# A change to a kernel

A Trainium2 kernel in Tile. Each change is traced through the code before it is run; then its result is given, and at the end why.

## The inputs

From the reference program:

~~~python
D_MODEL = 1024
BATCH = 1
SEQ = 1024
DEPTH = 2
MIX_WIDTH = D_MODEL
MLA_WIDTH = D_MODEL // 2
SSM_WIDTH = MIX_WIDTH - MLA_WIDTH
V_HEAD = 64
N_HEADS = MLA_WIDTH // V_HEAD
QK_NOPE = 64
QK_ROPE = 32
Q_LORA = D_MODEL // 4
KV_LORA = D_MODEL // 8
ROPE_BASE = 10000.0
Q_BLOCK = 128
ATTN_SCALE = 1.0 / math.sqrt(QK_NOPE + QK_ROPE)
SSM_CH = 16
SSM_GROUPS = SSM_WIDTH // SSM_CH
SSM_STATE = 64
STEP_MIN = 0.001
STEP_MAX = 0.1
OFF_KV = Q_LORA
OFF_KR = OFF_KV + KV_LORA
OFF_SSM = OFF_KR + QK_ROPE
IN_WIDTH = OFF_SSM + SSM_WIDTH
N_EXPERT_GROUPS = 4
EXPERTS_PER_GROUP = 8
N_EXPERTS = N_EXPERT_GROUPS * EXPERTS_PER_GROUP
TOP_K = 2
D_EXPERT = D_MODEL // 4
DISPATCH_BLOCK = 128
PLE_DIM = 256
EPS = 1e-6
kernel_name = "hymba_mla_s5_hiermoe_ple"
~~~

The reference program's inputs, by name, type and shape:

~~~text
x: float32 [1, 1024, 1024]
p: float32 [2, 1, 1024, 256]
positions: int32 [1, 1024]
g_mix_norm: float32 [2, 1024]
w_in: float32 [2, 1024, 928]
g_q_lat: float32 [2, 256]
w_q_up: float32 [2, 256, 768]
g_kv_lat: float32 [2, 128]
w_kv_up: float32 [2, 128, 1024]
ssm_a_re: float32 [2, 32, 64]
ssm_a_im: float32 [2, 32, 64]
ssm_b_re: float32 [2, 32, 64, 16]
ssm_b_im: float32 [2, 32, 64, 16]
ssm_c_re: float32 [2, 32, 16, 64]
ssm_c_im: float32 [2, 32, 16, 64]
ssm_d: float32 [2, 32, 16]
ssm_log_step: float32 [2, 32]
w_glu: float32 [2, 512, 512]
b_glu: float32 [2, 512]
g_attn_out: float32 [2, 512]
g_ssm_out: float32 [2, 512]
w_out: float32 [2, 1024, 1024]
g_moe_norm: float32 [2, 1024]
w_group_router: float32 [2, 1024, 4]
b_group_router: float32 [2, 4]
w_expert_router: float32 [2, 1024, 32]
b_expert_router: float32 [2, 32]
w_exp_gate: float32 [2, 32, 1024, 256]
w_exp_up: float32 [2, 32, 1024, 256]
w_exp_down: float32 [2, 32, 256, 1024]
g_ple_norm: float32 [2, 1024]
w_ple_gate: float32 [2, 1024, 1024]
w_ple_proj: float32 [2, 256, 1024]
g_final: float32 [1024]
~~~

## The kernel

This version passes the check below. Parts that the changes do not touch are left out, as marked.

~~~python
import math
from contextlib import ExitStack
import numpy as np
import concourse.bass as bass
import concourse.tile as tile
from concourse import mybir
from concourse.bass import ds
from concourse.masks import make_identity
F32 = mybir.dt.float32
F32R = mybir.dt.float32r
BF = mybir.dt.bfloat16
I32 = mybir.dt.int32
AF = mybir.ActivationFunctionType
OP = mybir.AluOpType
AX = mybir.AxisListType
PSUM = bass.MemoryType.PSUM
DRAM = bass.MemoryType.DRAM
D = 1024
S = 1024
NL = 2
NT = 8
H = 8
EPS = 1e-6
INW = 928
NG, NCH, NST = 32, 16, 64
NE, DE = 32, 256
NX = 3
NA = 6
NR = (14, 15)
SB = 1
NOV = 16
NS, E0 = 5, 8
NCOL = NE + NX + NOV
PD = 256
SCALE = 1.0 / math.sqrt(96.0)
TWO_PI_HI = 6.28125
TWO_PI_MID = float(np.float32(np.float16(2 * math.pi - TWO_PI_HI)))
TWO_PI_LO = 2 * math.pi - TWO_PI_HI - TWO_PI_MID
MAGIC = 12582912.0
def body(ctx, tc, io, out, dbg=None):
    nc = tc.nc
    V, A, G, T = nc.vector, nc.scalar, nc.gpsimd, nc.tensor
    dma = nc.sync.dma_start
    stop = dbg.get("stop") if dbg else None
    def r(ap):
        return ap.bitcast(F32)
    def pool(name, bufs, side, **kw):
        return tc.alloc_tile_pool(name=name, bufs=bufs, side=side, reuse_waits="tile", **kw)
    def bcast_row(ap, n):
        return bass.AP(tensor=ap.tensor, offset=ap.offset, ap=[[0, 128], [1, n]])
    const = ctx.enter_context(tc.tile_pool(name="const", bufs=1, side="left"))
    dram = ctx.enter_context(tc.tile_pool(name="dram", bufs=1, space=DRAM))
    st = ctx.enter_context(tc.tile_pool(name="st", bufs=4, side="left"))
    junk = ctx.enter_context(tc.tile_pool(name="junk", bufs=1, side="left"))
    ps = ctx.enter_context(tc.tile_pool(name="ps", bufs=2, space=PSUM))
    def big():
        return ps.tile([128, 1024], F32, name="big", tag="big")
    def trp():
        return ps.tile([128, 512], F32, name="trp", tag="trp")
    def accp():
        return ps.tile([128, 512], F32, name="accp", tag="accp")
    def dump(name, ap):
        if dbg is not None and name in dbg:
            dma(dbg[name], ap)
    hmid = [dram.tile([S, D], F32, name=f"hmid{l}") for l in range(NL)]
    hnext = dram.tile([S, D], F32, name="hnext")
    y2 = [dram.tile([2 * S, D], F32, name=f"y2{l}") for l in range(NL)]
    ysd = dram.tile([S, 512], F32, name="ysd")
    ppd = dram.tile([S, D], F32, name="ppd")
    btd = [dram.tile([128, NG, 128], F32, name=f"btd{l}") for l in range(NL)]
    cmd = [dram.tile([128, NG, 128], F32, name=f"cmd{l}") for l in range(NL)]
    ttd = [dram.tile([128, NG, 128], F32, name=f"ttd{l}") for l in range(NL)]
    kd = [dram.tile([8, 128, 128], F32, name=f"kd{l}") for l in range(NL)]
    cosd = [dram.tile([128, NG // 2, 128], F32, name=f"cosd{l}") for l in range(NL)]
    sind = [dram.tile([2, 128, NG // 2, 128], F32, name=f"sind{l}") for l in range(NL)]
    tview = lambda d: d.rearrange("(p t) c -> p t c", t=NT)
    ident = const.tile([128, 128], F32)
    make_identity(nc, ident)
    identb = const.tile([128, 128], BF)
    V.tensor_copy(identb, ident)
    nhalf = const.tile([128, 8], F32)
    V.memset(nhalf, -0.5)
    maskb = const.tile([128, 128], BF)
    trib = const.tile([128, 128], BF)
    onesb = const.tile([128, 128], BF)
    V.memset(onesb, 1.0)
    iota128 = const.tile([128, 128], F32)
    pcol = const.tile([128, 1], F32)
    sg = const.tile([128, 1], F32)
    code = const.tile([128, 2, NT], F32)
    desc4 = const.tile([128, 4], F32)
    desc32 = const.tile([128, 32], F32)
    edyn = const.tile([128, NE], F32)
    epos = const.tile([128, NE], F32)
    thr7 = const.tile([128, 7], F32)
    iov = const.tile([128, NX + NOV], F32)
    mask16 = const.tile([128, 16], F32)
    fold = const.tile([128, 64], F32)
    qtab = const.tile([128, S], F32)
    ktab = const.tile([128, NT, 64], F32)
    def iota(t_, pattern, base, cm):
        G.iota(t_, pattern, base=base, channel_multiplier=cm, allow_small_or_imprecise_dtypes=True)
# ... lines 103 to 114 left out
    V.tensor_scalar(trib, iota128, pcol, None, op0=OP.is_gt)
# ... lines 116 to 119 left out
    def rsqrt(dst, src, scale, bias):
        n = src.shape[1]
        m = st.tile([128, n], F32, name="rsq_m")
        G.tensor_scalar(m, src, scale, bias, op0=OP.mult, op1=OP.add)
        G.tensor_tensor(dst, m, nhalf[:, :n], OP.pow)
    def rms_col(src, n, name, scale=None, dst=None):
        ss = st.tile([128, 1], F32, name=name + "ss")
        jk = junk.tile([128, n], BF, name="junk", tag="junk")
        A.activation(jk, src, AF.Square, accum_out=ss)
        rs = dst if dst is not None else st.tile([128, 1], F32, name=name + "rs")
        rsqrt(rs, ss, scale if scale else 1.0 / n, EPS)
        return rs
    def split(Hd, Ld, src):
        A.activation(Hd, src, AF.Copy)
        V.tensor_tensor(Ld, src, r(Hd), OP.subtract)
    def wsplit(Hd, Ld, raw, g):
        if g is None:
            A.activation(Hd, raw, AF.Copy)
            V.tensor_tensor(Ld, raw, r(Hd), OP.subtract)
        else:
            A.activation(Hd, raw, AF.Copy, scale=g)
            V.scalar_tensor_tensor(Ld, raw, g, r(Hd), op0=OP.mult, op1=OP.subtract)
    def load_raw(stage, src, n, bufs=2):
        raw = stage.tile([128, n], F32, name="wraw", bufs=bufs)
        dma(raw, src)
        return raw
    def load_split(w, raw, g):
        wsplit(w[:, 0], w[:, 1], raw, g)
        return w
    def load_wide(wpool, stage, src, n, gcol, name, k0=0, k1=None, tiles=None, bufs=2):
        tiles = [] if tiles is None else tiles
        for k in range(k0, k1 or src.shape[0] // 128):
            raw = load_raw(stage, src[128 * k:128 * k + 128], n, bufs)
            tiles.append(load_split(wpool.tile([128, 2, n], F32R, name=f"{name}{k}", bufs=1), raw, gcol(k)))
        return tiles
    def transpose_split(xt, src, nk):
        for k4 in range(0, nk, 4):
            n = min(4, nk - k4)
            tp = trp()
            for k in range(n):
                T.transpose(tp[:, 128 * k:128 * k + 128], src[:, 128 * (k4 + k):128 * (k4 + k) + 128], ident)
            fl = lambda x: x.rearrange("p k c -> p (k c)")
            split(fl(xt[:, 0, k4:k4 + n]), fl(xt[:, 1, k4:k4 + n]), tp[:, 0:128 * n])
    def mm3(dst, xt, w, nk, c0, c1):
        for k in range(nk):
            xh, xl = xt[:, 0, k], xt[:, 1, k]
            wh, wl = w[k][:, 0, c0:c1], w[k][:, 1, c0:c1]
            T.matmul(dst, xh, wh, start=(k == 0), stop=False)
            T.matmul(dst, xh, wl, start=False, stop=False)
            T.matmul(dst, xl, wh, start=False, stop=(k == nk - 1))
    def step(gen, n=1):
        for _ in range(n):
            try:
                next(gen)
            except StopIteration:
                return False
        return True
    def drain(gen):
        while True:
            try:
                next(gen)
            except StopIteration as e:
                return e.value
    def reduce_angle(p, ang, n, name="ang_k"):
        k = p.tile([128, n], F32, name=name)
        V.tensor_scalar(k, ang, 1.0 / (2 * math.pi), MAGIC, op0=OP.mult, op1=OP.add)
        V.tensor_scalar(k, k, -MAGIC, None, op0=OP.add)
        for c in (TWO_PI_HI, TWO_PI_MID, TWO_PI_LO):
            V.scalar_tensor_tensor(ang, k, -c, ang, op0=OP.mult, op1=OP.add)
        V.tensor_scalar(ang, ang, math.pi, -math.pi, op0=OP.min, op1=OP.max)
    def sincos(p, ang, n):
        s = p.tile([128, n], F32, name="sc_s")
        c = p.tile([128, n], F32, name="sc_c")
        A.activation(s, ang, AF.Sin)
        V.scalar_tensor_tensor(c, ang, -1.0, ang, op0=OP.mult, op1=OP.max)
        V.tensor_scalar(c, c, -1.0, math.pi / 2, op0=OP.mult, op1=OP.add)
        A.activation(c, c, AF.Sin)
        return s, c
    gcols = []
    def gains(l):
        raw = st.tile([35, 128], F32, name="graw", bufs=1)
        pos = 0
        for nm, n in (("g_mix_norm", 8), ("g_q_lat", 2), ("g_kv_lat", 1), ("g_attn_out", 4),
                      ("g_ssm_out", 4), ("g_moe_norm", 8), ("g_ple_norm", 8)):
            dma(raw[pos:pos + n], io[nm][l].rearrange("(k p) -> k p", p=128))
            pos += n
        tp = trp()
        T.transpose(tp[:, 0:35], raw, ident[0:35, 0:35])
        gc = const.tile([128, 35], F32, name=f"gc{l}")
        V.tensor_copy(gc, tp[:, 0:35])
        gcols.append(gc)
    decay = const.tile([128, NL * NG], F32, name="decay")
    def rope_gen(side):
        rp = pool("rope", 1, side)
        colc = rp.tile([128, 128], F32, name="colc")
        cold = rp.tile([128, 128], F32, name="cold")
# ... lines 216 to 225 left out
        fcol = rp.tile([128, 2], F32, name="fcol")
        V.tensor_copy(fcol, tp[:, 0:256:128])
        tab = rp.tile([128, S], F32, name="tab")
        for q in range(2):
            cs_ = slice(512 * q, 512 * q + 512)
            ang = rp.tile([128, 512], F32, name="ang")
            posi = rp.tile([128, 512], I32, name="posi")
# ... lines 233 to 249 left out
    def cmul(eng, p, dr, di, ar, ai, br, bi, shape, name, eng2=None, tags=None):
        e2 = eng2 or eng
        tg = tags or (name + "x", name + ("y" if eng2 else "x"))
        t = p.tile([128] + shape, F32, name=tg[0])
        eng.tensor_tensor(dr, ar, br, OP.mult)
        eng.tensor_tensor(t, ai, bi, OP.mult)
        eng.tensor_tensor(dr, dr, t, OP.subtract)
        t2 = p.tile([128] + shape, F32, name=tg[1])
        e2.tensor_tensor(di, ar, bi, OP.mult)
        e2.tensor_tensor(t2, ai, br, OP.mult)
        e2.tensor_tensor(di, di, t2, OP.add)
    def s5_setup(l, side):
        LG = NG
        HG = LG // 2
        adma = nc.scalar.dma_start
        sp = pool("s5a", 1, side)
        par = sp.tile([128, 8, LG], F32, name="par")
        pai = sp.tile([128, 8, LG], F32, name="pai")
        Fr = sp.tile([128, 8, LG], F32, name="Fr")
        Fi = sp.tile([128, 8, LG], F32, name="Fi")
        bs1 = sp.tile([128, LG, NCH], F32, name="bs1")
        bs2 = sp.tile([128, LG, NCH], F32, name="bs2")
        cs1 = sp.tile([128, LG, NCH], F32, name="cs1")
        cs2 = sp.tile([128, LG, NCH], F32, name="cs2")
        dv = sp.tile([128, LG // 4, NCH], F32, name="dv")
        zt = sp.tile([16, 112], F32, name="zt")
        wc = sp.tile([128, 14, HG], F32, name="wc")
        s1 = pool("s5p", 1, side)
        nv = iter(range(100))
        def sv():
            return s1.tile([128, LG], F32, name=f"sv{next(nv)}")
        raw = s1.tile([LG, 4, NST], F32, name="lraw")
# ... lines 282 to 286 left out
        craw = s1.tile([128, 4, 128], F32, name="craw")
        adma(craw[:, :, 0:64], io["ssm_c_re"][l].rearrange("(b g) h p -> (g h) b p", b=4))
        adma(craw[:, :, 64:128], io["ssm_c_im"][l].rearrange("(b g) h p -> (g h) b p", b=4))
        braw = s1.tile([LG, 2, NST * NCH], F32, name="braw")
# ... lines 291 to 320 left out
        A.activation(gh(cs1), tp, AF.Copy, scale=sg)
# ... lines 322 to 347 left out
        pdr = s1.tile([128, 8, LG], F32, name="pdr")
        pdi = s1.tile([128, 8, LG], F32, name="pdi")
# ... lines 350 to 362 left out
        pr, pi = cs, sn
# ... lines 364 to 376 left out
        elo = sb.tile([128, 2, HG, 16], F32, name="elo", bufs=1)
        ehi = sb.tile([128, 2, HG, 8], F32, name="ehi", bufs=1)
# ... lines 379 to 388 left out
        def table(gb):
# ... lines 390 to 392 left out
            bl = sb.tile([128, 4, 8, NCH], F32, name="bl")
            t1 = sb.tile([128, 4, 8, NCH], F32, name="blt")
# ... lines 395 to 397 left out
            cm = sb.tile([128, 4, 9, NCH], F32, name="cm9")
            t2 = sb.tile([128, 4, 8, NCH], F32, name="cmt")
# ... lines 400 to 407 left out
            bt = sb.tile([128, 4, 128], F32, name="btc")
# ... lines 409 to 416 left out
            ks = sb.tile([128, 128], F32, name="ks")
# ... lines 418 to 421 left out
        def rotation(q):
# ... lines 423 to 426 left out
            er = sb.tile(sh, F32, name="bl")
            ei = sb.tile(sh, F32, name="cmt")
            cmul(V, sb, er, ei, hb(0), hb(1), lb(0), lb(1), [4, 8, 16], "", eng2=G, tags=("blt", "cm9"))
            en = sb.tile(sh, F32, name="btc")
# ... lines 431 to 446 left out
    class P1:
        def __init__(self, l, hin):
            self.l, self.hin, self.x = l, hin, {}
        def a(self, t, pool_, bufs):
            ht = pool_.tile([128, D], F32, name="ht", bufs=bufs)
            dma(ht, self.hin[:, t, :])
            rs = rms_col(ht, D, "h")
            V.tensor_scalar(ht, ht, rs, None, op0=OP.mult)
            self.x[t] = ht
        def b(self, t, pool_):
            xt = pool_.tile([128, 2, 8, 128], F32R, name="xt", bufs=2)
            transpose_split(xt, self.x[t], 8)
            self.x[t] = xt
        def mm(self, t, w):
            pz = big()
            mm3(pz[:, 0:416], self.x[t], w, 8, 0, 416)
            mm3(pz[:, 512:1024], self.x[t], w, 8, 416, INW)
            self.x[t] = pz
        def c(self, t, p1, zu):
            pz = self.x[t]
            zl = p1.tile([128, 416], F32, name="zl")
            A.activation(zl, pz[:, 0:416], AF.Copy)
            V.tensor_copy(zu[:, :, t, :], pz[:, 512:1024].rearrange("p (g h) -> p g h", h=NCH))
            self.x[t] = zl
        def d(self, t, p1):
# ... lines 472 to 474 left out
            zs = p1.tile([128, 512], F32, name="zs")
            V.tensor_scalar(zs[:, 0:256], zl[:, 0:256], rq, None, op0=OP.mult)
            V.tensor_scalar(zs[:, 256:384], zl[:, 256:384], rk, None, op0=OP.mult)
            ka = p1.tile([128, 32], F32, name="ka")
            kb = p1.tile([128, 32], F32, name="kb")
# ... lines 480 to 485 left out
        def e(self, t, lat, kk0):
            zs = self.x.pop(t)
            tp = trp()
            for k in range(4):
                T.transpose(tp[:, 128 * k:128 * k + 128], zs[:, 128 * k:128 * k + 128], ident)
            split(lat[:, 0, :, t::8], lat[:, 1, :, t::8], tp[:, 0:384].rearrange("p (k c) -> p k c", c=128))
            split(kk0[64:128, 0, t::8], kk0[64:128, 1, t::8], tp[64:128, 384:512])
    def first_pools(side):
        kp = pool("kka", 1, side)
        return kp, kp.tile([128, 2, S], F32R, name="kk0"), pool("win", 1, side)
    nxt = None
    hsrc = io["x"][0]
    for l in range(NL):
        hrows_in = hsrc
        hin = tview(hsrc)
        X, Y = ("left", "right") if l % 2 == 0 else ("right", "left")
        zup = pool("zu", 1, X)
        zu = zup.tile([128, NG, NT, NCH], F32, name="zu")
        latp = pool("lat", 1, X)
        lat = latp.tile([128, 2, 3, S], F32R, name="lat")
# ... lines 506 to 541 left out
        wq = p2a.tile([128, 2, 2, 8, 128], F32R, name="wq")
        wk = p2a.tile([128, 2, 2, 512], F32R, name="wk")
# ... lines 544 to 548 left out
        for j in range(2):
            raw = p1.tile([128, 512], F32, name="wraw")
# ... lines 551 to 557 left out
        vt = p2.tile([128, NT, 512], F32, name="vt")
        oo = p2.tile([128, NT, 512], F32, name="oo")
        kk = [kk0] + [p2.tile([128, 2, S], F32R, name=f"kk{i}") for i in (1, 2)]
# ... lines 561 to 563 left out
        qh, rv, pts = {}, {}, {}
        def v_proj(i):
            pv = accp()
            cs_ = slice(128 * i, 128 * i + 128)
            T.matmul(pv, lat[:, 0, 2, cs_], wk[:, 0, 1], start=True, stop=False)
            T.matmul(pv, lat[:, 0, 2, cs_], wk[:, 1, 1], start=False, stop=False)
            T.matmul(pv, lat[:, 1, 2, cs_], wk[:, 0, 1], start=False, stop=True)
            V.tensor_copy(vt[:, i, :], pv)
        def k_proj(j, c):
            cc = slice(512 * c, 512 * c + 512)
            pk = accp()
            T.matmul(pk, wk[:, 0, 0, 128 * j:128 * j + 128], lat[:, 0, 2, cc], start=True, stop=False)
            T.matmul(pk, wk[:, 0, 0, 128 * j:128 * j + 128], lat[:, 1, 2, cc], start=False, stop=False)
            T.matmul(pk, wk[:, 1, 0, 128 * j:128 * j + 128], lat[:, 0, 2, cc], start=False, stop=True)
            for hh in range(2):
                kt = kk[(2 * j + hh) % 3]
                src = pk[64 * hh:64 * hh + 64]
                A.activation(kt[0:64, 0, cc], src, AF.Copy)
                V.tensor_tensor(kt[0:64, 1, cc], src, r(kt[0:64, 0, cc]), OP.subtract)
        def q_proj(h, c):
            cc = slice(512 * c, 512 * c + 512)
            if c == 0:
                qh[h] = p2.tile([128, 2, S], F32R, name="qq", bufs=2)
            pq = accp()
            for k in range(2):
                T.matmul(pq, wq[:, 0, k, h], lat[:, 0, k, cc], start=(k == 0), stop=False)
                T.matmul(pq, wq[:, 0, k, h], lat[:, 1, k, cc], start=False, stop=False)
                T.matmul(pq, wq[:, 1, k, h], lat[:, 0, k, cc], start=False, stop=(k == 1))
            qf = p2.tile([128, 512], F32, name="qf")
            V.tensor_tensor(qf, pq, qtab[:, cc], OP.mult)
            split(qh[h][:, 0, cc], qh[h][:, 1, cc], qf)
        sps, prs = {}, {}
        def s_mm(h, i):
# ... lines 597 to 607 left out
            if i == 0:
                rv[h] = p2.tile([128, NT], F32, name="rinv", bufs=2)
            mx = st.tile([128, 1], F32, name="mx")
            V.reduce_max(mx, sp_[:, 0:n], AX.X, negate=True)
            pr_ = p2.tile([128, S], F32, name="pr", bufs=2)
            A.activation(pr_[:, 0:n], sp_[:, 0:n], AF.Exp, bias=mx, accum_out=rv[h][:, i:i + 1])
            prs[h, i] = pr_
        def t_mm(h, i):
            if i % 2 == 0:
                pts[h, i // 2] = p2.tile([128, 8, 256], F32, name="pt", bufs=2)
# ... lines 618 to 629 left out
        def pv_mm(h, ic):
# ... lines 631 to 640 left out
            ot = p2.tile([128, 256], F32, name="ot", bufs=2)
# ... lines 642 to 649 left out
        def attn_norm(ymp, t):
            ra = rms_col(oo[:, t, :], 512, "a")
            ats[t] = ymp.tile([128, 512], F32, name=f"at{t}")
            V.tensor_scalar(ats[t], oo[:, t, :], ra, None, op0=OP.mult)
        def glu_gen(l, ymp, p4a):
            yms = [ymp.tile([128, 512], F32, name=f"ym{t}") for t in range(NT)]
            xts = {}
            wg = [p4a.tile([128, 2, 512], F32R, name=f"wglu{k}", bufs=1) for k in range(4)]
            raws = []
            for k2 in range(2):
                raw = p4a.tile([128, 2, 512], F32, name="wraw")
                dma(raw, io["w_glu"][l].rearrange("(k p) c -> p k c", p=128)[:, 2 * k2:2 * k2 + 2])
                raws += [raw[:, 0], raw[:, 1]]
            bglu = p4a.tile([128, 512], F32, name="bglu", bufs=1)
# ... lines 664 to 672 left out
            def tr(t):
                xts[t] = p4a.tile([128, 2, 4, 128], F32R, name="yT")
                transpose_split(xts[t], yms[t], 4)
            tr(0)
            yield
            for t in range(NT):
# ... lines 679 to 682 left out
                th = p4a.tile([128, 512], F32, name="th")
# ... lines 684 to 690 left out
        zq = p2.tile([128, 128], F32, name="zq")
        V.memset(zq, 0.0)
        f4 = lambda x: x.rearrange("p g c -> p (g c)")
        def s5_gen():
            for gb in range(8):
                gs = slice(4 * gb, 4 * gb + 4)
                tl = {}
                for nm in ("bt", "cm", "tt", "cos", "sin"):
                    tl[nm] = p3.tile([128, 4, 128], F32, name="s5" + nm, bufs=1 if nm in ("cm", "tt") else 2)
# ... lines 700 to 709 left out
                u = p3.tile([128, 4, 128], F32, name="u", bufs=1)
# ... lines 711 to 715 left out
                va = p3.tile([128, 4, 128], F32, name="va", bufs=1)
                vb = p3.tile([128, 4, 128], F32, name="vb", bufs=1)
# ... lines 718 to 726 left out
                xa = p3.tile([128, 4, 128], F32, name="xa", bufs=1)
                xb = p3.tile([128, 4, 128], F32, name="vb", bufs=1)
# ... lines 729 to 738 left out
                yo = p3.tile([128, NT, 4, NCH], F32, name="va", bufs=1)
# ... lines 740 to 754 left out
        for n, (h, i) in enumerate(steps):
# ... lines 756 to 786 left out
            if (h, i) == (H - 1, 2):
                for k in range(2):
                    wout.append(load_split(woA.tile([128, 2, D], F32R, name=f"wout{k}"), raws[k], gc[:, 11 + k:12 + k]))
# ... lines 790 to 799 left out
        ewA = pool("ewA", NA, Y)
        ew = Experts(nc, io, l, ewA, NR[l])
        woB = pool("woB", 1, Y)
        wtiles = [woB.tile([128, 2, D], F32R, name=f"wo{k}") for k in range(6)]
        order = [2, 3, 4, 5, 1, 0]
        raws = []
        for k in (2, 4, 6):
            raw = ewA.tile([128, 2, D], F32, name="w8")
            dma(raw, io["w_out"][l].rearrange("(k p) c -> p k c", p=128)[:, k:k + 2])
            raws += [raw[:, 0], raw[:, 1]]
        for k in range(2, 8):
            wout.append(load_split(wtiles[order[k - 2]], raws[k - 2], gc[:, 11 + k:12 + k]))
            if k in (3, 5):
                step(glu)
        yms = drain(glu)
        w = wout
        p4a.release()
        p4 = pool("p4", 2, X)
        rsm = lgp.tile([128, NT], F32, name="rsm")
        brt = lgp.tile([128, 36], F32, name="brt")
        gmo = lgp.tile([128, 8], F32, name="gmo")
# ... lines 821 to 824 left out
        wrt = p4.tile([128, 8, 36], F32, name="wrt", bufs=1)
        for nm, c0, c1 in (("w_group_router", 0, 4), ("w_expert_router", 4, 36)):
            for h_ in range(2):
                dma(wrt[:, 4 * h_:4 * h_ + 4, c0:c1], io[nm][l].rearrange("(h p k) c -> h p k c", h=2, k=4)[h_])
        hrow = hmid[l].rearrange("(t p) c -> p t c", p=128)
        xts, hts = {}, {}
        mc = Moe(tc, io, l, gmo, rsm, hmid[l], y2[l], lgp, p4, ew, locals_=dict(
            ident=ident, trib=trib, onesb=onesb, iota128=iota128, code=code, desc4=desc4, desc32=desc32,
            thr7=thr7, iov=iov, edyn=edyn, epos=epos), trp=trp, accp=accp, big=big)
        def p4_b(t):
            ht = p4.tile([128, D], F32, name="ht", bufs=4)
            dma(ht, hrows_in[128 * t:128 * t + 128, :])
            hts[t] = ht
        def p4_c(t):
            xt2 = p4.tile([128, 2, 8, 128], F32R, name="xt")
            transpose_split(xt2[:, :, 0:4], ats[t], 4)
            transpose_split(xt2[:, :, 4:8], yms[t], 4)
            xts[t] = xt2
        def p4_d(t):
            ht = hts[t]
            po = big()
            for c0 in (0, 512):
                mm3(po[:, c0:c0 + 512], xts[t], w, 8, c0, c0 + 512)
                V.tensor_tensor(ht[:, c0:c0 + 512], ht[:, c0:c0 + 512], po[:, c0:c0 + 512], OP.add)
            del xts[t]
            dma(hrow[:, t, :], ht)
            rms_col(ht, D, "m", dst=rsm[:, t:t + 1])
        def p4_e(t):
            ht = hts.pop(t)
            xnt = p4.tile([128, 8, 128], F32, name="xnt")
            pl = accp()
            for k4 in (0, 4):
                tp = trp()
                for k in range(4):
                    T.transpose(tp[:, 128 * k:128 * k + 128], ht[:, 128 * k4 + k:128 * k4 + 512:4], ident)
                A.activation(xnt[:, k4:k4 + 4].rearrange("p k c -> p (k c)"), tp, AF.Copy)
                for k in range(k4, k4 + 4):
                    T.matmul(pl[:, 0:36], xnt[:, k], wrt[:, k], start=(k == 0), stop=(k == 7))
            lg = p4.tile([128, 36], F32, name="lg")
            V.scalar_tensor_tensor(lg, pl[:, 0:36], rsm[:, t:t + 1], brt, op0=OP.mult, op1=OP.add)
            mc.choose(t, lg)
        p4_b(0)
        p4_b(1)
        p4_c(0)
        V.tensor_tensor(wrt, wrt, gmo[:, :, None].to_broadcast([128, 8, 36]), OP.mult)
        for t in range(NT):
# ... lines 871 to 877 left out
            if t in (2, 3):
                ew.prefetch(t - 2, E0 + t - 2)
        woB.release()
        p4_e(NT - 1)
        p4.release()
        ymp.release()
        woA.release()
        ewB = pool("ewB", NR[l] - NA, Y)
        ew.add(ewB)
        rt = pool("rt", 1, X)
        mo = pool("mo", 2, X)
        rtb = pool("rtb", 1, X)
        mc.__dict__.update(rt=rt, mo=mo, rtb=rtb)
        pin = tview(io["p"][l, 0])
        pts = {}
        def pproj(wpj, t):
            pt = pts.pop(t, None)
            if pt is None:
                pt = mo.tile([128, PD], F32, name="sl")
                dma(pt, pin[:, t, :])
            pT = mo.tile([128, 4, 2, 128], F32R, name="xgT")[:, 0:2]
            transpose_split(pT, pt, 2)
            pp = big()
            for c0 in (0, 512):
                mm3(pp[:, c0:c0 + 512], pT, wpj, 2, c0, c0 + 512)
            pe = mo.tile([128, D], F32, name="yo")
            A.activation(pe, pp, AF.Copy)
            dma(tview(ppd)[:, t, :], pe)
        wpj = []
        for k in range(2):
            raw = mo.tile([128, D], F32, name="yo")
            dma(raw, io["w_ple_proj"][l][128 * k:128 * k + 128])
            wpj.append(load_split(ewB.tile([128, 2, D], F32R, name="w8"), raw, None))
        mc.start()
        for t in range(4):
            pproj(wpj, t)
        wple = []
        fill = [None, None]
        def extra(b):
            if b == 4:
                rtb.release()
                if l + 1 < NL:
                    fill[0] = s5_setup(l + 1, X)
                    step(fill[0], 2)
            if fill[0] and not step(fill[0]):
                fill[0] = None
            if b < 29:
                return
            if b == 29:
                assert fill[0] is None
                fill[1] = pool("wpj", 1, X)
                for t in range(4, NT):
                    pts[t] = fill[1].tile([128, PD], F32, name=f"pin{t}")
                    dma(pts[t], pin[:, t, :])
            if b < 33:
                for k, raw in raws:
                    wple.append(load_split(ewA.tile([128, 2, D], F32R, name="w8"), raw, gc[:, 27 + k:28 + k]))
            elif b == 33:
                for k, raw in raws:
                    fill.append(load_split(fill[1].tile([128, 2, D], F32R, name=f"wpj{k}"), raw, None))
            if b < 34:
                src, k0 = {29: ("w_ple_gate", 0), 30: ("w_ple_gate", 2), 31: ("w_ple_gate", 4), 32: ("w_ple_proj", 0),
                           33: ("w_ple_gate", 6)}[b]
                raws[:] = [(k, load_raw(fill[1], io[src][l][128 * k:128 * k + 128], D)) for k in (k0, k0 + 1)]
        raws = []
        mc.experts(extra)
        ewB.release()
        hmv = tview(hmid[l])
        y2v = y2[l].rearrange("(p t k) d -> p t k d", t=NT, k=2)
        last = l == NL - 1
        p6 = pool("p6", 2, Y)
        ov = tview(out[0]) if last else tview(hnext)
        hts = {}
        def p6_l(t):
            ht = pre.pop("ht") if "ht" in pre else p6.tile([128, D], F32, name="ht", bufs=4)
            dma(ht, hmv[:, t, :])
            yt = pre.pop("yt") if "yt" in pre else p6.tile([128, 2, D], F32, name="yt")
            dma(yt, y2v[:, t])
            hts[t] = [ht, yt]
        def p6_a(t):
            ht, yt = hts[t]
            V.tensor_tensor(ht, ht, yt[:, 0], OP.add)
            V.tensor_tensor(ht, ht, yt[:, 1], OP.add)
            rs = rms_col(ht, D, "e")
            V.tensor_scalar(yt[:, 0], ht, rs, None, op0=OP.mult)
        def p6_b(t):
            xt = pre.pop("xt") if "xt" in pre else p6.tile([128, 2, 8, 128], F32R, name="xt")
            transpose_split(xt, hts[t][1][:, 0], 8)
            hts[t][1] = xt
        def p6_c(t):
# ... lines 968 to 971 left out
            for c0 in (0, 512):
                cs_ = slice(c0, c0 + 512)
                pp = p6.tile([128, 512], F32, name="pp")
                dma(pp, tview(ppd)[:, t, cs_])
                th = p6.tile([128, 512], F32, name="th", bufs=1)
# ... lines 977 to 983 left out
        pre = {nm: p6.tile(sh, dt, name=nm, bufs=n) for nm, sh, dt, n in (
# ... lines 985 to 993 left out
        for k, raw in raws:
            w.append(load_split(p6.tile([128, 2, D], F32R, name=f"wpg{k}", bufs=1), raw, gc[:, 27 + k:28 + k]))
# ... lines 996 to 999 left out
        if last:
            gfp = pool("gf", 1, X)
            gf = gfp.tile([128, D], F32, name="gf")
# ... lines 1003 to 1030 left out
class Experts:
    def __init__(self, nc, io, l, first, n):
        self.nc, self.io, self.l, self.n = nc, io, l, n
        self.pools = [first]
        self.ready = {}
        self.i = 0
    def add(self, p):
        self.pools.append(p)
    def tile(self, second):
        p = self.pools[1 if second or self.i % self.n >= NA else 0]
        self.i += 1
        return p.tile([128, 2048], F32, name="w8")
    def load(self, e, second=False):
        dma = self.nc.sync.dma_start
        def sel(nm):
            a = self.io[nm][self.l]
            return a[e] if isinstance(e, int) else a[ds(e, 1)].rearrange("o k f -> (o k) f")
        gu = []
        for k0 in (0, 4):
            wt = self.tile(second).rearrange("p (a k c) -> p a k c", a=2, c=DE)
# ... lines 1051 to 1053 left out
        wd = self.tile(second).rearrange("p (k c) -> p k c", c=D)
        dma(wd, sel("w_exp_down").rearrange("(k p) f -> p k f", p=128))
        return gu, wd
    def prefetch(self, p, e):
        self.ready[p] = self.load(e)
class Moe:
    def __init__(self, tc, io, l, gmo, rsm, hm, y2, lgp, p4, ew, locals_, trp, accp, big):
        self.__dict__.update(tc=tc, nc=tc.nc, io=io, l=l, gmo=gmo, rsm=rsm, hm=hm, y2=y2, lgp=lgp, p4=p4, ew=ew,
                             trp=trp, accp=accp, big=big)
        self.__dict__.update(locals_)
        self.blk = 0
        self.scat = []
        self.vals = None
    def choose(self, t, lg):
        nc = self.nc
        V, A, G, T = nc.vector, nc.scalar, nc.gpsimd, nc.tensor
        if t == 0:
            def t_(shape, name, dt=F32):
                return self.lgp.tile([128] + shape, dt, name=name)
            self.EE = t_([2, NT, 32], "EE")
            self.Mb = t_([NT, 32], "Mb", BF)
            self.ww = t_([2, NT], "ww")
            self.pos = t_([2, NT], "pos")
            self.vals = (self.code, self.ww, self.rsm[:, None, :].to_broadcast([128, 2, NT]))
            self.ps0 = self.accp()
        EE, Mb, ww, pos = self.EE, self.Mb, self.ww, self.pos
        f = lambda n, name: self.p4.tile([128, n], F32, name=name)
        gl, el = lg[:, 0:4], lg[:, 4:36]
        gm, ng, gi, gp = f(1, "gm"), f(1, "ng"), f(1, "gi"), f(1, "gp")
        geq, gx, em, qe = f(4, "geq"), f(4, "gx"), f(32, "em"), f(32, "qe")
        V.reduce_max(gm, gl, AX.X)
        G.tensor_scalar(ng, gm, -1.0, None, op0=OP.mult)
        V.scalar_tensor_tensor(geq, gl, gm, self.desc4, op0=OP.is_equal, op1=OP.mult)
        V.reduce_max(gi, geq, AX.X)
        V.tensor_scalar(geq, geq, gi, -1e30, op0=OP.is_lt, op1=OP.mult)
        V.tensor_tensor(em.rearrange("p (g e) -> p g e", e=8), el.rearrange("p (g e) -> p g e", e=8),
                        geq[:, :, None].to_broadcast([128, 4, 8]), OP.add)
        A.activation(gx, gl, AF.Exp, bias=ng, accum_out=gp)
        mm = []
        for k in range(2):
            m, mi = f(1, f"m{k}"), f(1, "mi")
            V.reduce_max(m, em, AX.X)
            mm.append(m)
            V.scalar_tensor_tensor(qe, em, m, self.desc32, op0=OP.is_equal, op1=OP.mult)
            V.reduce_max(mi, qe, AX.X)
            V.tensor_scalar(EE[:, k, t], qe, mi, None, op0=OP.is_equal)
            if k == 0:
                V.scalar_tensor_tensor(em, EE[:, 0, t], -1e30, em, op0=OP.mult, op1=OP.add)
        V.tensor_tensor(Mb[:, t], EE[:, 0, t], EE[:, 1, t], OP.add)
        pr = self.accp()
        for j in range(t):
            T.matmul(pr[:, 0:32], self.onesb, Mb[:, j], start=(j == 0), stop=False)
        T.matmul(pr[:, 0:32], self.trib, Mb[:, t], start=(t == 0), stop=True)
        tmp = self.p4.tile([128, 2, 32], F32, name="tmpk")
        V.tensor_tensor(tmp, EE[:, :, t], pr[:, None, 0:32].to_broadcast([128, 2, 32]), OP.mult)
        V.reduce_sum(pos[:, :, t], tmp, AX.X)
        dl, den = f(1, "dlt"), f(1, "wden")
        V.tensor_tensor(dl, mm[1], mm[0], OP.subtract)
        A.activation(dl, dl, AF.Exp)
        V.tensor_scalar(den, dl, 1.0, None, op0=OP.add)
        V.tensor_tensor(den, den, gp, OP.mult)
        V.reciprocal(ww[:, 0, t:t + 1], den)
        V.tensor_tensor(ww[:, 1, t:t + 1], ww[:, 0, t:t + 1], dl, OP.mult)
        R = self.p4.tile([128, 2, 3, NS], F32, name="R0")
        for i, v in enumerate(self.vals):
            V.tensor_tensor(R[:, :, i], EE[:, :, t, E0:E0 + NS], v[:, :, t, None].to_broadcast([128, 2, NS]), OP.mult)
        for k in range(2):
            oh = self.p4.tile([128, 128], F32, name="oh")
            (V if k else G).tensor_scalar(oh, self.iota128, pos[:, k, t:t + 1], None, op0=OP.is_equal)
            T.matmul(self.ps0[:, 0:3 * NS], oh, R[:, k].rearrange("p a b -> p (a b)"), start=(t == 0 and k == 0),
                     stop=(t == NT - 1 and k == 1), skip_group_check=True)
    def columns(self, ps_, n, c0):
        V, A = self.nc.vector, self.nc.scalar
        V.tensor_scalar(self.drow[:, c0:c0 + n], ps_[:, 0:n], -1.0, None, op0=OP.add)
        V.tensor_scalar(self.trow[:, c0:c0 + n], self.drow[:, c0:c0 + n], 1, None, op0=OP.arith_shift_right)
        A.activation(self.wsl[:, :, c0:c0 + n], ps_[:, n:3 * n].rearrange("p (a b) -> p a b", a=2), AF.Copy)
    def start(self):
        rt = self.rt
        self.drow = rt.tile([128, NCOL], I32, name="drow")
        self.trow = rt.tile([128, NCOL], I32, name="trow")
        self.wsl = rt.tile([128, 2, NCOL], F32, name="wsl")
        self.order = rt.tile([128, 32 + NOV], I32, name="ord")
        self.nrem = rt.tile([128, 1], I32, name="nrem")
        self.xgs = [rt.tile([128, D], F32, name=f"xg{i}") for i in range(4)]
        for x in self.xgs:
            self.nc.gpsimd.memset(x, 0.0)
        self.columns(self.ps0, NS, 0)
    def route(self):
        nc = self.nc
        V, A, G, T = nc.vector, nc.scalar, nc.gpsimd, nc.tensor
        EE, Mb, ww, pos, order = self.EE, self.Mb, self.ww, self.pos, self.order
        def t_(shape, name, dt=F32):
            return self.rtb.tile([128] + shape, dt, name=name)
# ... lines 1147 to 1156 left out
        V.scalar_tensor_tensor(ov, nov, 1.0, self.edyn, op0=OP.min, op1=OP.mult)
        dn = t_([32], "dn")
        V.tensor_tensor(dn, self.edyn, ov, OP.subtract)
        pn, po = t_([32], "pn"), t_([32], "po")
# ... lines 1161 to 1169 left out
        V.scalar_tensor_tensor(place, pn, float(NS), self.edyn, op0=OP.add, op1=OP.mult)
# ... lines 1171 to 1178 left out
        tmp = t_([2, NT, 32], "tmp")
        def per_token(dst, tab):
            V.tensor_tensor(tmp, EE, tab[:, None, None, :].to_broadcast([128, 2, NT, 32]), OP.mult)
            V.reduce_sum(dst, tmp, AX.X)
        pt = t_([2, NT], "ptok")
        per_token(pt, place)
        yield
        ND = NE - NS
        EP = t_([2, NT, ND], "EP")
        V.tensor_tensor(EP, pt[:, :, :, None].to_broadcast([128, 2, NT, ND]),
                        self.iota128[:, None, None, NS:NE].to_broadcast([128, 2, NT, ND]), OP.is_equal)
        R = t_([2, NT, 3, ND], "R")
        for i, v in enumerate(self.vals):
            (G if i == 1 else V).tensor_tensor(R[:, :, :, i], EP, v[:, :, :, None].to_broadcast([128, 2, NT, ND]), OP.mult)
        def slots(src, rhs, n, c0):
            ps_ = self.accp()
            for k in range(2):
                for t in range(NT):
                    oh = self.rtb.tile([128, 128], F32, name="oh", bufs=4)
                    (V if (t % 4) else G).tensor_scalar(oh, self.iota128, src[:, k, t:t + 1], None, op0=OP.is_equal)
                    T.matmul(ps_[:, 0:3 * n], oh, rhs(k, t), start=(k == 0 and t == 0), stop=(k == 1 and t == NT - 1))
            self.columns(ps_, n, c0)
# ... lines 1201 to 1209 left out
        pend = t_([32], "pend")
# ... lines 1211 to 1219 left out
        V.tensor_scalar(eid, eid, 31.0, None, op0=OP.min)
# ... lines 1221 to 1235 left out
        V.tensor_scalar(h1, hi, 1.0, None, op0=OP.is_equal)
# ... lines 1237 to 1240 left out
        V.scalar_tensor_tensor(oc, oc, 1.0, df, op0=OP.add, op1=OP.add)
        V.tensor_scalar(h1, hi, 0.0, None, op0=OP.is_gt)
        V.tensor_tensor(oc, oc, h1, OP.mult)
        V.tensor_scalar(oc, oc, -1.0, None, op0=OP.add)
        NW = NX + NOV
        C = t_([2, NT, NW], "C")
# ... lines 1247 to 1253 left out
    def gather(self, col):
        xg = self.xgs[self.blk % len(self.xgs)]
        self.blk += 1
        self.nc.gpsimd.indirect_dma_start(
            out=xg, out_offset=None, in_=self.hm, in_offset=bass.IndirectOffsetOnAxis(ap=self.trow[:, col:col + 1], axis=0),
            bounds_check=S - 1, oob_is_err=False)
        return xg
    def xpose(self, xg):
        T, V = self.nc.tensor, self.nc.vector
        xgT = self.mo.tile([128, 8, 128], F32, name="xgT")
        gmo = self.gmo
        for k4 in (0, 4):
            tp = self.trp()
            for k in range(4):
                T.transpose(tp[:, 128 * k:128 * k + 128], xg[:, 128 * k4 + k:128 * k4 + 512:4], self.ident)
            V.tensor_tensor(xgT[:, k4:k4 + 4], tp.rearrange("p (k c) -> p k c", c=128),
                            gmo[:, k4:k4 + 4, None].to_broadcast([128, 4, 128]), OP.mult)
        return xgT
    def up(self, xgT, wgu, col):
        nc, mo = self.nc, self.mo
        pg = self.accp()
        for k in range(8):
            nc.tensor.matmul(pg.rearrange("p (a c) -> p a c", a=2), xgT[:, k], wgu[k], start=(k == 0), stop=(k == 7))
        rstd = self.wsl[:, 1, col:col + 1]
        sl = mo.tile([128, DE], F32, name="sl")
        nc.scalar.activation(sl, pg[:, 0:DE], AF.Silu, scale=rstd)
        hd = mo.tile([128, DE], F32, name="hd")
        nc.vector.scalar_tensor_tensor(hd, pg[:, DE:512], rstd, sl, op0=OP.mult, op1=OP.mult)
        return hd
    def down(self, hd, wd, col):
        nc, mo, tc = self.nc, self.mo, self.tc
        T = nc.tensor
# ... lines 1286 to 1288 left out
        hT = mo.tile([128, 2, 128], F32, name="hT")
        nc.scalar.activation(hT.rearrange("p k c -> p (k c)"), tp[:, 0:256], AF.Copy)
        py = self.big()
        for c0 in (0, 512):
            for k in range(2):
                T.matmul(py[:, c0:c0 + 512], hT[:, k], wd[:, k, c0:c0 + 512], start=(k == 0), stop=(k == 1))
        yo = mo.tile([128, D], F32, name="yo")
        ia = nc.scalar.activation(yo[:, 0:512], py[:, 0:512], AF.Copy, scale=self.wsl[:, 0, col:col + 1])
        iv = nc.vector.tensor_scalar(yo[:, 512:1024], py[:, 512:1024], self.wsl[:, 0, col:col + 1], None, op0=OP.mult)
        self.last = (ia.ins, iv.ins)
# ... lines 1299 to 1304 left out
    def experts(self, extra):
        nc, tc, ew = self.nc, self.tc, self.ew
        V = nc.vector
# ... lines 1308 to 1312 left out
        def expert_at(j):
            return nc.values_load(self.order[0:1, j:j + 1], engines=(mybir.EngineType.SP,), min_val=0, max_val=NE - 1)
        def load(p):
            if p < NE and p not in ws:
                ws[p] = ew.ready[p] if p in ew.ready else ew.load(E0 + p if p < NS else expert_at(p), p >= NE - (4, 2)[self.l])
        def stage_t(b):
            if b < nb:
                xT[b] = self.xpose(xg.pop(b))
# ... lines 1321 to 1343 left out
        drow, trow, wsl, order, mo = self.drow, self.trow, self.wsl, self.order, self.mo
# ... lines 1345 to 1347 left out
        with tc.For_i(0, nrem, 1):
# ... lines 1349 to 1351 left out
            for dst, c0 in ((drow, col), (trow, col), (wsl[:, 0], col), (wsl[:, 1], col), (order, NE)):
                tt = mo.tile([128, NOV], dst.dtype, name="shf" + ("i" if dst.dtype == I32 else "f"))
                V.tensor_copy(tt[:, 0:n], dst[:, c0 + 1:c0 + 1 + n])
                V.tensor_copy(dst[:, c0:c0 + n], tt[:, 0:n])
_INS = ["x", "p", "positions", "g_mix_norm", "w_in", "g_q_lat", "w_q_up", "g_kv_lat", "w_kv_up",
# ... lines 1357 to 1360 left out
_OUTS = [((1, S, D), "float32")]
def kernel(**inputs):
# ... lines 1363 to 1365 left out
    arrays, io = {}, {}
    for name in _INS:
        a = np.ascontiguousarray(inputs[name])
        arrays[f"in_{name}_dram"] = a
        io[name] = nc.dram_tensor(f"in_{name}_dram", a.shape, mybir.dt.from_np(a.dtype), kind="ExternalInput").ap()
    out = nc.dram_tensor("out_0_dram", _OUTS[0][0], mybir.dt.from_np(np.dtype(_OUTS[0][1])), kind="ExternalOutput").ap()
# ... lines 1372 to 1376 left out
~~~

## The check

Each version is built for the chip and then run in the instruction-level simulator with its race detector on. The run must end, and the outputs must be finite and agree with the reference within bounds. A version can fail by a data race, a semaphore race, a deadlock, NaN or inf, wrong values, a read of memory that it has not written, or a refusal by the build. The simulator fills memory that was never written with NaN and refuses most reads of bytes that still belong to an earlier tile. Tile gives a tile its slot at its first write; tiles of one tag take their slots in the order in which the code first writes them, while other ready work may be reordered; a deadlock over slots is found when the kernel is built. The race detector takes semaphore waits and drains, with what follows from them, as order. Queue order serves between TensorE's matmuls and transposes, except in the row-tile case below; on another engine it does not order a compute instruction's write after an earlier compute instruction's read, whatever the distance. It also counts as data races, when nothing orders them, two engines on one PSUM bank and 32-partition quadrant, reads included; two matmuls from different row tiles of one tiling mode into one bank and quadrant; and two Pool instructions in which different Q7 cores both read or both write the same 16 partitions, the cores being counted from each operand's start partition. A wait on an engine's compute instruction covers its earlier compute instructions. Most reads of SBUF or PSUM bytes last written under another tensor's name are refused, padding included.

## Change 1, to the kernel above

~~~diff
--- before.py
+++ after.py
@@ -166,7 +166,8 @@
             wh, wl = w[k][:, 0, c0:c1], w[k][:, 1, c0:c1]
             T.matmul(dst, xh, wh, start=(k == 0), stop=False)
             T.matmul(dst, xh, wl, start=False, stop=False)
-            T.matmul(dst, xl, wh, start=False, stop=(k == nk - 1))
+            last = T.matmul(dst, xl, wh, start=False, stop=(k == nk - 1))
+        return last.ins
     def step(gen, n=1):
         for _ in range(n):
             try:
@@ -831,6 +832,8 @@
         mc = Moe(tc, io, l, gmo, rsm, hmid[l], y2[l], lgp, p4, ew, locals_=dict(
             ident=ident, trib=trib, onesb=onesb, iota128=iota128, code=code, desc4=desc4, desc32=desc32,
             thr7=thr7, iov=iov, edyn=edyn, epos=epos), trp=trp, accp=accp, big=big)
+        pin = tview(io["p"][l, 0])
+        pins = [lgp.tile([128, PD], F32, name=f"pin{j}") for j in range(4)]
         def p4_b(t):
             ht = p4.tile([128, D], F32, name="ht", bufs=4)
             dma(ht, hrows_in[128 * t:128 * t + 128, :])
@@ -844,14 +847,17 @@
             ht = hts[t]
             po = big()
             for c0 in (0, 512):
-                mm3(po[:, c0:c0 + 512], xts[t], w, 8, c0, c0 + 512)
+                end = mm3(po[:, c0:c0 + 512], xts[t], w, 8, c0, c0 + 512)
                 V.tensor_tensor(ht[:, c0:c0 + 512], ht[:, c0:c0 + 512], po[:, c0:c0 + 512], OP.add)
+                if t > 1:
+                    with tc.issue_after(end):
+                        (mc.slot if c0 else mc.rank)(t - 2)
             del xts[t]
             dma(hrow[:, t, :], ht)
             rms_col(ht, D, "m", dst=rsm[:, t:t + 1])
         def p4_e(t):
             ht = hts.pop(t)
-            xnt = p4.tile([128, 8, 128], F32, name="xnt")
+            xnt = p4.tile([128, 8, 128], F32, name="xnt", bufs=1)
             pl = accp()
             for k4 in (0, 4):
                 tp = trp()
@@ -875,26 +881,33 @@
             p4_d(t)
             if t:
                 p4_e(t - 1)
-            if t in (2, 3):
-                ew.prefetch(t - 2, E0 + t - 2)
+            if t == 2:
+                ew.prefetch(0, E0)
+            elif t == 3:
+                raw = ewA.tile([128, 2, D], F32, name="w8")
+                dma(raw, io["w_ple_proj"][l].rearrange("(k p) c -> p k c", p=128))
+                wpj = [ewA.tile([128, 2, D], F32R, name="w8") for k in range(2)]
+                for j in range(4):
+                    dma(pins[j], pin[:, j, :])
+            elif t in (4, 5):
+                load_split(wpj[t - 4], raw[:, t - 4], None)
         woB.release()
         p4_e(NT - 1)
+        for t in (NT - 2, NT - 1):
+            mc.rank(t)
+            mc.slot(t)
         p4.release()
         ymp.release()
         woA.release()
         ewB = pool("ewB", NR[l] - NA, Y)
         ew.add(ewB)
+        ew.i += 3
         rt = pool("rt", 1, X)
         mo = pool("mo", 2, X)
         rtb = pool("rtb", 1, X)
         mc.__dict__.update(rt=rt, mo=mo, rtb=rtb)
-        pin = tview(io["p"][l, 0])
-        pts = {}
         def pproj(wpj, t):
-            pt = pts.pop(t, None)
-            if pt is None:
-                pt = mo.tile([128, PD], F32, name="sl")
-                dma(pt, pin[:, t, :])
+            pt = pins[t % 4]
             pT = mo.tile([128, 4, 2, 128], F32R, name="xgT")[:, 0:2]
             transpose_split(pT, pt, 2)
             pp = big()
@@ -903,11 +916,6 @@
             pe = mo.tile([128, D], F32, name="yo")
             A.activation(pe, pp, AF.Copy)
             dma(tview(ppd)[:, t, :], pe)
-        wpj = []
-        for k in range(2):
-            raw = mo.tile([128, D], F32, name="yo")
-            dma(raw, io["w_ple_proj"][l][128 * k:128 * k + 128])
-            wpj.append(load_split(ewB.tile([128, 2, D], F32R, name="w8"), raw, None))
         mc.start()
         for t in range(4):
             pproj(wpj, t)
@@ -926,9 +934,9 @@
             if b == 29:
                 assert fill[0] is None
                 fill[1] = pool("wpj", 1, X)
-                for t in range(4, NT):
-                    pts[t] = fill[1].tile([128, PD], F32, name=f"pin{t}")
-                    dma(pts[t], pin[:, t, :])
+                for j in range(4):
+                    pins[j] = lgp.tile([128, PD], F32, name=f"pin{j}")
+                    dma(pins[j], pin[:, 4 + j, :])
             if b < 33:
                 for k, raw in raws:
                     wple.append(load_split(ewA.tile([128, 2, D], F32R, name="w8"), raw, gc[:, 27 + k:28 + k]))
@@ -1066,7 +1074,7 @@
         self.vals = None
     def choose(self, t, lg):
         nc = self.nc
-        V, A, G, T = nc.vector, nc.scalar, nc.gpsimd, nc.tensor
+        V, A, G = nc.vector, nc.scalar, nc.gpsimd
         if t == 0:
             def t_(shape, name, dt=F32):
                 return self.lgp.tile([128] + shape, dt, name=name)
@@ -1076,7 +1084,8 @@
             self.pos = t_([2, NT], "pos")
             self.vals = (self.code, self.ww, self.rsm[:, None, :].to_broadcast([128, 2, NT]))
             self.ps0 = self.accp()
-        EE, Mb, ww, pos = self.EE, self.Mb, self.ww, self.pos
+            self.pend = {}
+        EE, Mb, ww = self.EE, self.Mb, self.ww
         f = lambda n, name: self.p4.tile([128, n], F32, name=name)
         gl, el = lg[:, 0:4], lg[:, 4:36]
         gm, ng, gi, gp = f(1, "gm"), f(1, "ng"), f(1, "gi"), f(1, "gp")
@@ -1100,13 +1109,6 @@
             if k == 0:
                 V.scalar_tensor_tensor(em, EE[:, 0, t], -1e30, em, op0=OP.mult, op1=OP.add)
         V.tensor_tensor(Mb[:, t], EE[:, 0, t], EE[:, 1, t], OP.add)
-        pr = self.accp()
-        for j in range(t):
-            T.matmul(pr[:, 0:32], self.onesb, Mb[:, j], start=(j == 0), stop=False)
-        T.matmul(pr[:, 0:32], self.trib, Mb[:, t], start=(t == 0), stop=True)
-        tmp = self.p4.tile([128, 2, 32], F32, name="tmpk")
-        V.tensor_tensor(tmp, EE[:, :, t], pr[:, None, 0:32].to_broadcast([128, 2, 32]), OP.mult)
-        V.reduce_sum(pos[:, :, t], tmp, AX.X)
         dl, den = f(1, "dlt"), f(1, "wden")
         V.tensor_tensor(dl, mm[1], mm[0], OP.subtract)
         A.activation(dl, dl, AF.Exp)
@@ -1117,11 +1119,24 @@
         R = self.p4.tile([128, 2, 3, NS], F32, name="R0")
         for i, v in enumerate(self.vals):
             V.tensor_tensor(R[:, :, i], EE[:, :, t, E0:E0 + NS], v[:, :, t, None].to_broadcast([128, 2, NS]), OP.mult)
+        self.pend[t] = R
+    def rank(self, t):
+        V, T = self.nc.vector, self.nc.tensor
+        pr = self.trp()[:, 0:32]
+        for j in range(t):
+            T.matmul(pr, self.onesb, self.Mb[:, j], start=(j == 0), stop=False)
+        T.matmul(pr, self.trib, self.Mb[:, t], start=(t == 0), stop=True)
+        tmp = self.p4.tile([128, 2, 32], F32, name="tmpk")
+        V.tensor_tensor(tmp, self.EE[:, :, t], pr[:, None, :].to_broadcast([128, 2, 32]), OP.mult)
+        V.reduce_sum(self.pos[:, :, t], tmp, AX.X)
+    def slot(self, t):
+        V, G, T = self.nc.vector, self.nc.gpsimd, self.nc.tensor
+        R, pos = self.pend.pop(t), self.pos
         for k in range(2):
             oh = self.p4.tile([128, 128], F32, name="oh")
             (V if k else G).tensor_scalar(oh, self.iota128, pos[:, k, t:t + 1], None, op0=OP.is_equal)
             T.matmul(self.ps0[:, 0:3 * NS], oh, R[:, k].rearrange("p a b -> p (a b)"), start=(t == 0 and k == 0),
-                     stop=(t == NT - 1 and k == 1), skip_group_check=True)
+                     stop=(t == NT - 1 and k == 1))
     def columns(self, ps_, n, c0):
         V, A = self.nc.vector, self.nc.scalar
         V.tensor_scalar(self.drow[:, c0:c0 + n], ps_[:, 0:n], -1.0, None, op0=OP.add)
~~~

### Trace

1. The hunks, in order.
- `mm3` returns its last matmul's `.ins`; no operand changes.
- New `pins`: four `lgp` tiles [128, 256] F32, tags pin0 to pin3; `pin` is defined earlier.
- `p4_d`: for t > 1, `rank(t-2)` follows the c0=0 half and `slot(t-2)` the c0=512 half, under `tc.issue_after(end)`.
- `xnt` goes to bufs=1.
- Loop: only expert position 0 is prefetched. t=3 loads `raw` and names two `wpj` tiles in ewA (tag w8) and loads `pins`; t=4, 5 split. `rank` and `slot` for 6, 7 follow `p4_e(7)`. `ew.i += 3`.
- `pproj` reads `pins[t % 4]`.
- The old `wpj` load through ewB goes.
- b == 29 refills `pins` under the same tags with rows 4 to 7.
- `choose` drops `T`, adds `pend`, loses the rank block.
- `rank` uses a `trp` tile; `slot` accumulates into `ps0` (tag accp) without `skip_group_check=True`.

2. Does R0 outlive its two slots? p4 has bufs=2. Code order per trip: `p4_d(t)` [rank(t-2), slot(t-2)], then `p4_e(t-1)` [choose(t-1)].
- t=1: choose(0) writes R#0.
- t=2: slot(0) reads R#0, choose(1) writes R#1.
- t=5: slot(3) reads R#3, choose(4) writes R#4.
- t=7: slot(5), choose(6). Then choose(7), slot(6), slot(7).
At most R#6 and R#7 are live together, so two slots suffice. `rank(t)` reads `Mb[:, 0..t]` and `EE[:, :, t]`, which choose(t) wrote a trip earlier. `pos[:, :, t]` is written by `reduce_sum` in rank(t) ahead of slot(t).

3. The accp tag, 2 slots. `ps0 = self.accp()` is named in choose(0) but first written in slot(0), at t=2. Code order of first writes is pl(0), pl(1)'s place after ps0: pl(0) at t=1, ps0 in `p4_d(2)`, pl(1) in `p4_e(1)`. `ps0` holds one slot until `columns(self.ps0, NS, 0)`. Each `pl` cycles through the other and is freed by the `lg` instruction. With `pr` gone from this tag there is less pressure than before.

4. The trp tag, 2 slots. `pr` is written by t+1 matmuls into columns 0:32 and read once by `tmp`; then it is freed. `xt` transposes in `p4_c` and `tp` in `p4_e` are likewise freed by their own copies. `pr[:, None, :].to_broadcast([128, 2, 32])` is the one PSUM input of that VectorE instruction, the other being `EE` in SBUF, which the Trainium skill's page "PSUM — Partial Sum Buffer" allows. Only written columns are read. Start is set at j=0, or on the `trib` matmul when t=0.

5. Can `issue_after` close a cycle? For t=2: `end` of half 0 depends on `xts[2]`, `w` and a `big` slot. rank(0)'s matmuls wait behind it. Half 1 does not need rank(0). slot(0)'s matmuls wait behind half 1's `end` and need `oh` (2 slots, freed by those matmuls) and R#0. `po(t)` needs `po(t-2)` freed by its two adds, which need only `ht` and `mm3`. `xts[t]` needs trp slots, whose earlier holder `pr(t-4)` was queued behind `end` of trip t-2. Every edge points to an earlier instruction in code order, so no cycle forms.

6. The `ps0` group. slot(0) k=0 has start; slot(7) k=1 has stop; all 16 matmuls write columns 0:15 of the same bank, in code order. Matmuls of other groups come between them, into big, trp and the other accp slot. Those are other banks, and the PSUM page limits a `first_mm` clear to the bank of its own output, so the sum survives. Is the dropped `skip_group_check=True` needed? The interleaving alone does not show it: in `p4_e` the open `pl` group has `T.transpose` writes to `tp` in its middle without that flag. What the check tests, the Trainium skill does not say. One printed difference: `ps0` was first written while `pr` competed for the same tag, and that is gone. A refusal here is possible and cannot be derived.

7. The ewA ring, tag w8, NA=6 slots of 8 KiB ([128, 2, 1024] at 4 bytes equals [128, 2048] F32). First writes:
- three `w_out` raws, freed after their splits;
- expert position 0 at t=2: 3 tiles (i=0, 1, 2);
- `raw` at t=3, `wpj[0]` at t=4, `wpj[1]` at t=5.
The last six are live together: exactly 6. `raw` frees after t=5, `wpj` after `pproj(wpj, 3)`. No further ewA tile is printed before `mc.experts`. `ew.i` goes from 3 to 6, the value the two prefetches gave before. So `load(1)` takes the `ew.load(E0 + 1)` path with i=6, 7, 8, and `i % n >= NA` sends them to ewB. ewB has 8 slots in layer 0 (i=6 to 13) and 9 in layer 1 (i=6 to 14), and no longer holds `wpj`. At i=14 (layer 0) the ring returns to ewA: six tiles, 14 to 19, follow `raw`, `wpj` and expert 0's tiles. Whole sequence: every expert from position 1 on is shifted by three against the old ring. Correction to any reading that the ring is unchanged: position p now starts at i=3p+3 rather than 3p. The ring still holds n consecutive tiles, so its depth is the same. At the tail, `wple` takes 6 ewA tiles from b=30 to 32, while loads with `p >= NE - (4, 2)[l]` go to ewB. Layer 0: positions 28 to 31 need 12 ewB tiles through 8 slots, as the flag forced before. The lookahead lines of `experts` are left out, so the tail is not traced further.

8. `load_split(wpj[k], raw[:, k], None)`: `raw` comes from `"(k p) c -> p k c"`, so `raw[:, k]` is rows 128k to 128k+127, the rows the old loop loaded. Both halves are written before `pproj` reads them.

9. `pins`. Rows j=0 to 3 are loaded at t=3 and read by `pproj(wpj, j)`. At b=29 new tiles of tags pin0 to pin3 take rows 4+j; `pins[t % 4]` for t=4 to 7 gives j=0 to 3. The old tiles' readers are all earlier, so the slots free. The calls for t=4 to 7 and the release of `lgp` are left out. `lgp` already outlives `experts`, since `EE` and `gmo` are read there.

10. Space. `pins` add 4 KiB per buffer of `lgp`. During p4, `xnt` at bufs=1 returns 4 KiB. During the expert phase the 4 KiB stay, less the 4 KiB that `fill[1]` gave up late, and `s5_setup` is live from b=4. The total cannot be formed. `xnt` with one slot: its writes wait for the previous eight router matmuls, which need nothing later.

11. Removed waits. The rank block's dependencies moved with it. The old `sl` and `yo` uses only shared tags; `sl` is still written in `up` before its read.

12. Weighing. No race, stale read, wrong index or slot cycle follows from the printed lines. Two refusals remain possible and unproven: the group check on `ps0`, and SBUF space from `pins`. The riskiest access is the long `ps0` accumulation with foreign matmuls between; it is closed by `self.ps0 = self.accp()` holding its own bank from start to stop. The forecast is a pass, with a build refusal as the main alternative.

Verdict before the run: it passes the check (chance of passing: 62 in 100).

### Result

The version passed the check.

## Why change 1 passed

A near version produced NaN or inf:

~~~text
NonfiniteError: y20_72 has 14336 nan elements, 5.46875%
~~~

From that version to this one:

~~~diff
--- before.py
+++ after.py
@@ -1123,8 +1123,8 @@
     def rank(self, t):
         V, T = self.nc.vector, self.nc.tensor
-        pr = self.ps0[:, 32 * t + 32:32 * t + 64]
+        pr = self.trp()[:, 0:32]
         for j in range(t):
-            T.matmul(pr, self.onesb, self.Mb[:, j], start=(j == 0), stop=False, skip_group_check=True)
-        T.matmul(pr, self.trib, self.Mb[:, t], start=(t == 0), stop=True, skip_group_check=True)
+            T.matmul(pr, self.onesb, self.Mb[:, j], start=(j == 0), stop=False)
+        T.matmul(pr, self.trib, self.Mb[:, t], start=(t == 0), stop=True)
         tmp = self.p4.tile([128, 2, 32], F32, name="tmpk")
         V.tensor_tensor(tmp, self.EE[:, :, t], pr[:, None, :].to_broadcast([128, 2, 32]), OP.mult)
@@ -1137,5 +1137,5 @@
             (V if k else G).tensor_scalar(oh, self.iota128, pos[:, k, t:t + 1], None, op0=OP.is_equal)
             T.matmul(self.ps0[:, 0:3 * NS], oh, R[:, k].rearrange("p a b -> p (a b)"), start=(t == 0 and k == 0),
-                     stop=(t == NT - 1 and k == 1), skip_group_check=True)
+                     stop=(t == NT - 1 and k == 1))
     def columns(self, ps_, n, c0):
         V, A = self.nc.vector, self.nc.scalar
~~~

The rule comes from the Trainium skill's page "PSUM — Partial Sum Buffer": a matmul with `first_mm` clears the written-bits of its whole bank on the quadrants it writes, so two groups open in one bank and quadrant cannot both start. `ps0` is open from slot(0) to slot(7), 16 matmuls, and `rank` is interleaved with them. The line `pr = self.trp()[:, 0:32]` keeps rank's starts in another bank.

The near version used `pr = self.ps0[:, 32 * t + 32:32 * t + 64]`, with `skip_group_check=True` on all three matmul lines. The columns are disjoint from 0:15, but the bank is the same. rank(1) to rank(7) each start with `start=(j == 0)` while the group is open, so slot(t) at k=0 overwrites the sum. Only tile 7's terms survive; other entries are 0, and `columns` makes `drow` -1. Those rows of `y2` are likely never scattered and keep the NaN fill: 14336 elements are 14 × 1024, 5.46875% of 262144, a [128, 2, 1024] read. The message names no instruction and the scatter lines are left out.

In the kernel before the change, `pr = self.accp()` was its own live tile, hence another bank. On the chip the page predicts wrong values with no error; not run.

The trace in hindsight. The forecast was right. Step 6 decided it: `ps0` keeps its own bank and other starts land elsewhere; step 4 placed `pr` in trp.

Step 7 is false at "position p now starts at i=3p+3 rather than 3p", set against the old ring without exception: position 0 still starts at i=0; the shift holds from p=1.

Step 2 is false for t=7 at "which choose(t) wrote a trip earlier": choose(7) runs in `p4_e(NT - 1)` after the loop, and rank(7) follows it with no trip between; the order of write and read still holds.

Step 7's tail, step 9's `pproj` calls for t=4 to 7 and the `lgp` release, and step 10's space total rested on left-out lines. The result settles both open refusals: `ps0` passes without `skip_group_check=True`, and `pins` fit.

To carry over. When a change interleaves new matmul groups with a long-open PSUM accumulation, check that every `start=True` between its first and last matmul lands in another bank or quadrant; disjoint columns of one tile do not protect the sum.
